# A change to a kernel

A Trainium2 kernel in raw Bass. Each change is traced through the code before it is run; then its result is given, and at the end why.

## The inputs

From the reference program:

~~~python
D_MODEL = 2048
BATCH = 1
SEQ = 256
DEPTH = 1
GDN_HEAD_DIM = 128
GDN_HEADS = D_MODEL // GDN_HEAD_DIM
GDN_WIDTH = GDN_HEADS * GDN_HEAD_DIM
CONV_K = 4
CHUNK = 64
SWA_HEAD_DIM = 64
SWA_Q_HEADS = D_MODEL // SWA_HEAD_DIM
SWA_KV_HEADS = SWA_Q_HEADS // 8
SWA_Q_WIDTH = SWA_Q_HEADS * SWA_HEAD_DIM
SWA_KV_WIDTH = SWA_KV_HEADS * SWA_HEAD_DIM
WINDOW = 128
N_BRANCH = 2
D_FF = 4 * D_MODEL
PROJ_SIZES = (3 * GDN_WIDTH, GDN_WIDTH, GDN_HEADS, GDN_HEADS, SWA_Q_WIDTH, SWA_KV_WIDTH, SWA_KV_WIDTH, N_BRANCH * D_MODEL)
D_IN = 3 * GDN_WIDTH + GDN_WIDTH + 2 * GDN_HEADS + SWA_Q_WIDTH + 2 * SWA_KV_WIDTH + N_BRANCH * D_MODEL
NORM_EPS = 1e-6
kernel_name = "hybrid_gdn_swa_gated_parallel_trunk"
_drawn_inputs = setup_inputs
def setup_inputs(seed: int = 0) -> dict:
    key = jax.random.key(seed)
    ks = jax.random.split(key, 16)
    f32 = jnp.float32
    nrm = lambda k, shape, scale: jax.random.normal(k, shape, f32) * scale
    dt = jnp.exp(jax.random.uniform(ks[5], (DEPTH, GDN_HEADS), f32, np.log(1e-3), np.log(1e-1)))
    return {
        "x": jax.random.normal(ks[0], (BATCH, SEQ, D_MODEL), f32),
        "norm1_g": 1.0 + nrm(ks[1], (DEPTH, D_MODEL), 0.02),
        "w_in": nrm(ks[2], (DEPTH, D_MODEL, D_IN), D_MODEL ** -0.5),
        "conv_w": nrm(ks[3], (DEPTH, CONV_K, 3 * GDN_WIDTH), CONV_K ** -0.5),
        "a_log": jnp.log(jax.random.uniform(ks[4], (DEPTH, GDN_HEADS), f32, 1.0, 16.0)),
        "dt_bias": dt + jnp.log(-jnp.expm1(-dt)),
        "gdn_norm_g": 1.0 + nrm(ks[6], (DEPTH, GDN_HEAD_DIM), 0.02),
        "attn_sinks": nrm(ks[7], (DEPTH, SWA_Q_HEADS), 0.5),
        "w_branch_gdn": nrm(ks[8], (DEPTH, GDN_WIDTH, D_MODEL), GDN_WIDTH ** -0.5),
        "w_branch_swa": nrm(ks[9], (DEPTH, SWA_Q_WIDTH, D_MODEL), SWA_Q_WIDTH ** -0.5),
        "w_out": nrm(ks[10], (DEPTH, D_MODEL, D_MODEL), D_MODEL ** -0.5),
        "norm2_g": 1.0 + nrm(ks[11], (DEPTH, D_MODEL), 0.02),
        "w_ff_up": nrm(ks[12], (DEPTH, D_MODEL, D_FF), D_MODEL ** -0.5),
        "w_ff_down": nrm(ks[13], (DEPTH, D_FF, D_MODEL), D_FF ** -0.5),
        "final_norm_g": 1.0 + nrm(ks[14], (D_MODEL,), 0.02),
    }
def setup_inputs(seed=0):
    import zlib
    import numpy as np
    out = dict(_drawn_inputs(seed))
    spreads = {}
    factors = {'norm1_g': 4.347,
     'gdn_norm_g': 8.0,
     'attn_sinks': 142.203,
     'norm2_g': 12.745,
     'final_norm_g': 21.416}
    for name, (base, spread) in spreads.items():
        noise = np.random.default_rng([zlib.crc32(name.encode()), seed]).standard_normal(out[name].shape)
        drawn = base * np.exp(spread * noise) if base else spread * noise
        out[name] = jnp.asarray(drawn.astype(out[name].dtype))
    for name, factor in factors.items():
        out[name] = (out[name] * factor).astype(out[name].dtype)
    return out
~~~

## The kernel

This version passes the check below. Parts that the changes do not touch are left out, as marked.

~~~python
from contextlib import ExitStack
import concourse.bass as bass
from concourse import mybir
import numpy as np
ALU = mybir.AluOpType
ACT = mybir.ActivationFunctionType
F32 = mybir.dt.float32
F32R = mybir.dt.float32r
AX_X = mybir.AxisListType.X
P = 128
T = 256
NT = T // P
# ... lines 13 to 15 left out
NB = 512
HG = 4
NG = 4
C = 64
NCH = T // C
U = NT * HG
HQ = 8
# ... lines 23 to 36 left out
CH_HALF = FF_UP * CPO + FF_DOWN * 2 * CPO
N_CHUNKS = CH_FF + 2 * CH_HALF
G, BETA, BHALF, K_OUT, Q_OUT, K_DEC, DCOL, CHDEC0, CHDEC1 = range(9)
M_AT, M_X, M_U, M_V, M_B0, M_B1, M_KQ = range(7)
ITEM_K, ITEM_Q, ITEM_V, ITEM_Z = range(4)
FRONT = {ITEM_K: 0, ITEM_Q: 1, ITEM_V: 25, ITEM_Z: 37}
BANK = {ITEM_K: 0, ITEM_Q: 2, ITEM_V: 2, ITEM_Z: 2}
TAPS = {ITEM_K: (0, 1, 2), ITEM_Q: (3, 5, 7), ITEM_V: (26, 28, 31)}
TANH = {ITEM_K: 3, ITEM_Q: 9, ITEM_V: 32}
SILU = {ITEM_K: 4, ITEM_Q: 10, ITEM_V: 33}
BACK = {ITEM_K: 10, ITEM_Q: 16, ITEM_V: 34}
# ... lines 48 to 56 stand in the diff
            return where.enter_context(nc.sbuf_tensor(name, shape, dt))
        def sem(name):
            return ctx.enter_context(nc.semaphore(name))
        masks = sb("masks_sb", [P, 5 * P + 12 * C])
        colp = sb("colp_sb", [P, 48 * 4 + 2 * KT + 3])
        rowp = sb("rowp_sb", [P, 128])
        stat = sb("stat", [P, 32])
        part = sb("part", [P, NT, 4])
        align = sb("align", [P, 208])
        raw = sb("raw", [P, RING, CK * NB])
        w_hi = sb("w_hi", [P, RING, CK * NB], F32R)
        w_lo = sb("w_lo", [P, RING, CK * NB], F32R)
        hT_hi = sb("hT_hi", [P, KT, T], F32R)
        hT_lo = sb("hT_lo", [P, KT, T], F32R)
        xres = sb("xres", [P, NT, D])
        kT = sb("kT", [P, 4, T])
        vs = sb("vs", [P, NT, 4 * C])
# ... lines 74 to 76 left out
        with ExitStack() as mixers:
            og_hi = sb("og_hi", [P, KT, T], F32R, mixers)
            og_lo = sb("og_lo", [P, KT, T], F32R, mixers)
            with ExitStack() as gdn:
                rawg = sb("rawg", [P, 4, NT, NB], where=gdn)
                cT = sb("cT", [P, HG, T], where=gdn)
# ... lines 83 to 86 left out
                zs = sb("zs", [P, HG, T], where=gdn)
                mats = sb("mats", [P, 7, U, C], where=gdn)
                solve = sb("solve", [P, U, 2, C], where=gdn)
                S = sb("S", [P, HG, P], where=gdn)
# ... lines 91 to 94 left out
            with ExitStack() as swa:
                os_hi = sb("os_hi", [P, KT, T], F32R, swa)
                os_lo = sb("os_lo", [P, KT, T], F32R, swa)
                gb = sb("gb", [P, NT, NB], where=swa)
                qfix = sb("qfix", [P, NT, NB], where=swa)
                qTs = sb("qTs", [P, 4, T], where=swa)
                kfix = sb("kfix", [P, T], where=swa)
                vfix = sb("vfix", [P, NT, C], where=swa)
                dist = sb("dist_sb", [P, 3 * P], where=swa)
                sbuf_s = sb("sbuf_s", [P, 2, 3 * P], where=swa)
                prob = sb("prob", [P, 2, 3 * P], where=swa)
                probT = sb("probT", [P, 2, 3 * P], where=swa)
                oS = sb("oS", [P, NT, NB], where=swa)
                slf = sb("slf", [P, 2, HQ], where=swa)
                r3 = sb("r3", [P, HQ, 3], where=swa)
                negm = sb("negm", [P, HQ, 2], where=swa)
                lsum = sb("lsum", [P, HQ, 2], where=swa)
                esink = sb("esink", [P, HQ, 2], where=swa)
        with ExitStack() as mlp:
            act_hi = sb("act_hi", [P, 32, T], F32R, mlp)
            act_lo = sb("act_lo", [P, 32, T], F32R, mlp)
# ... lines 116 to 119 left out
        J = ctx.enter_context(nc.psum_tensor("J", [P, 4, NB], F32))
        ident, tri, tri_swap, chunk_ones, ones = (masks[:, i * P:(i + 1) * P] for i in range(5))
        (tri64, eye64, low, upi, up, nlow1, nup1, *up_level) = (
            masks[:, 5 * P + i * C:5 * P + (i + 1) * C] for i in range(12))
# ... lines 124 to 175 left out
        dist_in, qfix_done, fix_done, q_T, qT_a, qT_d = (
            sem(n) for n in ("dist_in", "qfix_done", "fix_done", "q_T", "qT_a", "qT_d"))
        score_done, bias_done, max_link, negm_done, exps_done = (
            sem(n) for n in ("score_done", "bias_done", "max_link", "negm_done", "exps_done"))
        p_T, pT_copied, pv_done, l_link, oS_done = (sem(n) for n in ("p_T", "pT_copied", "pv_done", "l_link", "oS_done"))
# ... lines 181 to 187 left out
        def _(sp):
# ... lines 189 to 203 left out
            sp.dma_start(dist[:], dist_d).then_inc(dist_in, 16)
            stream(first_swa, OUT_FF * CPO // RING)
            sp.dma_start(fgain[:], fgain_d).then_inc(dist_in, 16)
# ... lines 207 to 212 left out
        def _(pe):
            mm, tr = nc.tensor.matmul, nc.tensor.transpose
# ... lines 215 to 254 left out
            def gdn_step(h, g):
# ... lines 256 to 265 left out
                for n in (ITEM_K, ITEM_Q, ITEM_V):
                    if h == BACK[n]:
# ... lines 268 to 271 left out
                        for t in range(NT):
                            for m in range(HG):
                                ins = tr(J[:, BANK[n] + t, m * P:(m + 1) * P], src[:, m, t * P:(t + 1) * P], ident)
                        ins.then_inc(back_T, 1)
                if h == TK or h == TQ:
# ... lines 277 to 279 left out
                    for t in range(NT):
                        for m in range(HG):
                            ins = tr(J[:, 2 * n + t, m * P:(m + 1) * P], src[:, t, m * P:(m + 1) * P], ident)
                    ins.then_inc(qk_T, 1)
                if h == ROWS:
                    pe.wait_ge(rows_rhs, 2 * g + 2)
                    pe.wait_ge(conv_tap, 9 * g + 6)
                    mm(J[:, 2], chunk_ones, mat(M_B0), start=True, stop=True)
                    mm(J[:, 3], chunk_ones, mat(M_B1), start=True, stop=True).then_inc(rows_done, 1)
                if h == KKQ:
# ... lines 290 to 292 left out
                    for bank in range(2):
                        for u in range(U):
                            t, hd = divmod(u, HG)
                            for ck in range(2):
                                c = 2 * t + ck
                                kc = kq[:, hd, c * P + ck * C:c * P + ck * C + C]
                                qc = kq[:, hd, c * P + (1 - ck) * C:c * P + (1 - ck) * C + C]
                                ins = mm(J[ck * C:ck * C + C, 2 + bank, u * C:(u + 1) * C], kc,
                                         qc if bank else kc, start=True, stop=True)
                    ins.then_inc(kkq_done, 1)
                def per_chunk(bank, lhs, rhs, done):
                    for u in range(U):
                        for ck in range(2):
                            r = slice(ck * C, ck * C + C)
                            ins = mm(J[r, bank, u * C:(u + 1) * C], lhs[r, u], rhs[r, u], start=True, stop=True)
# ... lines 308 to 330 left out
                for c in range(NCH):
                    t, ck = divmod(c, 2)
                    kr = slice(ck * C, ck * C + C)
                    if h == P1[c]:
# ... lines 335 to 337 left out
                        for hd in range(HG):
                            ins = mm(J[:, 0, hd * P:(hd + 1) * P], kq[:, hd, c * P:(c + 1) * P], S[:, hd],
                                     start=True, stop=True)
                        ins.then_inc(p1_done, 1)
                    if h == P2[c]:
# ... lines 343 to 345 left out
                        for hd in range(HG):
                            ins = mm(J[:, 1, hd * P:(hd + 1) * P], solve[kr, t * HG + hd].rearrange("p a c -> p (a c)"),
                                     RH[kr, hd * P:(hd + 1) * P], start=True, stop=True)
                        ins.then_inc(p2_done, 1)
                    if h == P3[c]:
                        pe.wait_ge(vo_done, NCH * g + (c + 1))
                        if c == 0:
                            pe.wait_ge(kdec_done, g + 1)
                        for hd in range(HG):
                            ins = mm(J[:, 2, hd * P:(hd + 1) * P], kn[kr, t, hd * P:(hd + 1) * P],
                                     VO[kr, hd * P:(hd + 1) * P], start=True, stop=True)
                        ins.then_inc(p3_done, 1)
                if h == OT:
                    pe.wait_ge(on_done, g + 1)
                    turn_group(qn, 0, o_T)
            def swa_step(h, j):
                if h == 3:
# ... lines 363 to 398 stand in the diff
                    pe.wait_ge(params_in, 48)
                    pe.wait_ge(wba_ready, 2)
                    for t in range(NT):
                        tok = slice(t * P, (t + 1) * P)
                        for kt in range(KT):
                            w = slice(kt * 32, (kt + 1) * 32)
                            o = J[:, 0, t * 32:(t + 1) * 32]
                            mm(o, hT_hi[:, kt, tok], wba_hi[:, w], start=(kt == 0), stop=False)
                            mm(o, hT_hi[:, kt, tok], wba_lo[:, w], start=False, stop=False)
                            ins = mm(o, hT_lo[:, kt, tok], wba_hi[:, w], start=False, stop=(kt == KT - 1))
                    ins.then_inc(ba_done, 1)
                if h == 32:
                    pe.wait_ge(g_ready, 3)
                    gall = sc[:, G].rearrange("p t h -> p (t h)")
                    for i, lhs in enumerate((tri, chunk_ones, tri_swap)):
                        mm(J[:, 1, i * 32:(i + 1) * 32], lhs, gall, start=True, stop=True)
                    mm(J[:, 1, 96:160], ones, sc[:, CHDEC0:CHDEC1 + 1].rearrange("p c t h -> p (c t h)"),
# ... lines 416 to 442 left out
            def kv_step(h):
                gdn_step(h, NG - 1)
                if h == 66:
                    pe.wait_ge(kv_a, 1)
                    pe.wait_ge(kv_d, 1)
                    for m in range(4):
                        for t in range(NT):
                            ins = tr(J[:, 2 + m // 2, (m % 2) * T + t * P:(m % 2) * T + (t + 1) * P],
                                     kdup[:, t, m * P:(m + 1) * P], ident)
# ... lines 452 to 510 left out
        def _(act):
            A = nc.scalar.activation
            def split(q, k):
# ... lines 514 to 519 left out
                A(w_hi[:, slot], raw[:, slot], ACT.Copy).then_inc(hi_ready, 1)
# ... lines 521 to 540 left out
            def squares(i, dst):
                w = slice(i * NB, (i + 1) * NB)
                for t in range(NT):
                    ins = A(dst[:, t, w], xres[:, t, w], ACT.Square, accum_out=part[:, t, i:i + 1])
# ... lines 545 to 559 left out
            def gdn_step(h, g):
# ... lines 561 to 566 left out
                for n in (ITEM_K, ITEM_Q, ITEM_V):
                    if h == FRONT[n]:
# ... lines 569 to 575 left out
                        for m in range(HG):
                            ins = A(dst[:, m], J[:, BANK[n] + m // 2, (m % 2) * T:(m % 2 + 1) * T], ACT.Copy,
# ... lines 578 to 583 left out
                for n, dst, dst3 in ((ITEM_K, kn, kn3), (ITEM_Q, qn, qn3)):
                    if h == BACK[n]:
                        act.wait_ge(back_T, 3 * g + (n + 1))
                        for u in range(U):
                            ins = A(dst3[:, u], J[:, BANK[n] + u // HG, (u % HG) * P:(u % HG + 1) * P], ACT.Square,
                                    accum_out=rg[:, 0 if n == ITEM_K else 1, u:u + 1])
                        ins.then_inc(nsq_done, 1)
                    if h == NORM[n]:
                        act.wait_ge(nr_done, 2 * g + (n + 1))
                        for u in range(U):
                            ins = A(dst3[:, u], J[:, BANK[n] + u // HG, (u % HG) * P:(u % HG + 1) * P], ACT.Copy,
                                    scale=rg[:, n, u:u + 1])
                        ins.then_inc(norm_done, 1)
                if h == TK:
                    act.wait_ge(qk_T, 2 * g + 1)
                    dst = kq[:, :, 0:T].rearrange("p h (a c) -> p h a c", a=4)[:, :, 0:4:3]
                    A(dst, J[:, 0].rearrange("p (h a c) -> p h a c", h=HG, a=2), ACT.Copy).then_inc(kq_a, 1)
                if h == TQ:
                    act.wait_ge(qk_T, 2 * g + 2)
                    for t in range(NT):
                        ins = A(kq[:, :, t * T + C:t * T + C + P], J[:, 2 + t].rearrange("p (h t) -> p h t", h=HG), ACT.Copy)
                    ins.then_inc(kq_a, 1)
                if h == ROWS:
                    act.wait_ge(arg_done, g + 1)
                    A(mat(M_X), mat(M_X), ACT.Exp)
                    A(mat(M_U), mat(M_U), ACT.Exp, scale=-1.0)
                    A(mat(M_B0), J[:, 3].rearrange("p (u c) -> p u c", u=U), ACT.Copy).then_inc(exp_done, 1)
                for lv in range(LEVELS):
                    if h == INV + 3 * lv:
                        act.wait_ge(vpass, LEVELS * g + (lv + 1))
                        A(mat(M_V), J[:, 0].rearrange("p (u c) -> p u c", u=U), ACT.Copy).then_inc(vcopy, 1)
                if h == QTM:
                    act.wait_ge(qt_done, g + 1)
                    for ck in range(2):
                        r = slice(ck * C, ck * C + C)
                        ins = A(solve[r, :, 1 - ck], J[r, 3].rearrange("p (u c) -> p u c", u=U), ACT.Copy)
                    ins.then_inc(qt_copied, 1)
                for c in range(NCH):
                    if h == P2[c]:
                        act.wait_ge(p2_done, NCH * g + (c + 1))
                        A(VO, J[:, 1], ACT.Copy).then_inc(vo_done, 1)
                for t in range(NT):
                    if h == P2[2 * t + 1] + 1:
                        act.wait_ge(o_done, NCH * g + (2 * t + 2))
                        for u in range(t * HG, (t + 1) * HG):
                            ins = A(cT2[:, u * P:(u + 1) * P], qn3[:, u], ACT.Square, accum_out=rg[:, 2, u:u + 1])
                        ins.then_inc(osq_done, 1)
                if h == OT:
                    for b in range(2):
                        act.wait_ge(og_f, 2 * g + (3 + b))
                        A(og_hi[:, bass.ds(g * HG + 2 * b, 2), :], cT[:, 2 * b:2 * b + 2], ACT.Copy).then_inc(og_hi_done, 1)
            def swa_step(h, j):
                if h == 0:
                    act.wait_ge(sq_d, 4)
                    act.wait_ge(sq_a, 4)
                    A(qfix[:], xres[:, :, bass.ds(j * NB, NB)], ACT.Copy).then_inc(qfix_done, 1)
# ... lines 640 to 658 stand in the diff
                        ins = A(os_hi[:, bass.ds(j * 4 + 2 * b, 2), :], J[:, b].rearrange("p (a t) -> p a t", a=2), ACT.Copy)
                    ins.then_inc(os_hi_done, 1)
            act.dma_start(masks[:, 0:P], masks_d[:, 0:P]).then_inc(ident_in, 16)
            act.dma_start(colp[:], colp_d).then_inc(colp_in, 16)
            act.wait_ge(colp_in, 16)
            for k in range(AHEAD):
                split(0, k)
                if k < 2:
                    turn(0, k)
            tb, e, l, ea = ba[:, 64:96], ba[:, 128:160], ba[:, 160:192], ba[:, 192:224]
            ba3 = ba[:, 0:64].rearrange("p (t b h) -> p t b h", t=NT, b=2)
            def decay_step(h):
                if h < 2 * 2 * 4 and h % 2 == 0:
                    i, t = divmod(h // 2, NT)
                    w = slice(i * NB, (i + 1) * NB)
                    act.wait_ge(x_in[i], 16)
                    A(nat1[:, t, w], xres[:, t, w], ACT.Square, accum_out=part[:, t, i:i + 1]).then_inc(ssq_x, 1)
                if h == 17:
                    act.wait_ge(params_in, 48)
                    A(wba_hi[:], w_ba_sb, ACT.Copy).then_inc(wba_ready, 1)
                if h == 20:
                    act.wait_ge(ba_link, 1)
                    A(tb.rearrange("p (t h) -> p t h", t=NT), ba3[:, :, 0], ACT.Tanh, scale=0.5)
                    A(ea, a_log, ACT.Exp).then_inc(ba_act, 1)
# ... lines 683 to 685 left out
                    A(e, e, ACT.Exp, scale=-1.0).then_inc(ba_act, 1)
                    act.wait_ge(ba_act, 3)
                    A(l, e, ACT.Ln, bias=1.0).then_inc(ba_act, 1)
                if h == 32:
                    act.wait_ge(decay_done, 1)
                    fl = lambda k: sc[:, k].rearrange("p t h -> p (t h)")
                    A(fl(K_OUT), J[:, 1, 0:32], ACT.Exp)
                    A(fl(DCOL), J[:, 1, 0:32], ACT.Copy)
                    A(fl(Q_OUT), J[:, 1, 64:96], ACT.Exp)
                    A(sc[:, CHDEC0:CHDEC1 + 1].rearrange("p c t h -> p (c t h)"), J[:, 1, 96:160], ACT.Exp).then_inc(ba_act, 1)
                    act.wait_ge(ba_link, 6)
                    A(fl(K_DEC), fl(K_DEC), ACT.Exp).then_inc(ba_act, 1)
# ... lines 698 to 702 left out
            def window(q0, jobs):
                for n in range(4):
                    def ops(n=n):
                        if isinstance(q0, int) and n == 0:
                            act.wait_ge(r_x, 3)
                        A(rawg[:, n, 0], acc[:, n % 2, 0], ACT.Copy, scale=row_scale(0, 0)).then_inc(rawg_a, 1)
# ... lines 709 to 713 left out
            def kv_step(h):
                gdn_step(h, NG - 1)
                if h == 66:
                    act.wait_ge(kv_T, 1)
                    for b in range(2):
                        ins = A(kT[:, 2 * b:2 * b + 2], J[:, 2 + b].rearrange("p (a t) -> p a t", a=2), ACT.Copy)
                    ins.then_inc(kT_done, 1)
            for n in range(5):
                def ops(n=n):
                    if n == 0:
                        act.wait_ge(front_T, 4 * NG - 3)
                        A(kdup[:, 0].rearrange("p (k d c) -> p k d c", k=4, d=2),
                          acc[:, 0, 0, 0:T].rearrange("p (k c) -> p k c", k=4).unsqueeze(2).broadcast_to([P, 4, 2, C]), ACT.Copy,
                          scale=row_scale(0, 0))
                        A(vs[:, 0], acc[:, 0, 0, T:2 * T], ACT.Copy, scale=row_scale(0, 0)).then_inc(kv_a, 1)
                    else:
                        A(xres[:, 0, (n - 1) * NB:n * NB], acc[:, n % 2, 0], ACT.Copy,
# ... lines 731 to 799 left out
        def _(dve):
            V = nc.vector
            tt, ts, stt = V.tensor_tensor, V.tensor_scalar, V.scalar_tensor_tensor
            def split(q, k):
# ... lines 804 to 807 left out
                tt(w_lo[:, slot], raw[:, slot], w_hi[:, slot].bitcast(F32), ALU.subtract).then_inc(lo_ready, 1)
# ... lines 809 to 826 left out
            def gdn_step(h, g):
                if h == 0:
# ... lines 829 to 832 left out
                    V.tensor_copy(cwg[:], conv_w[:, :, bass.ds(g * HG, HG), :]).then_inc(par_ready, 1)
# ... lines 834 to 839 left out
                for i, n, dst in ((0, ITEM_K, kn3), (1, ITEM_Q, qn3)):
                    if h == BACK[n] + 1:
                        dve.wait_ge(nsq_done, 2 * g + (i + 1))
                        f = (1.0, float(P))[i]
                        ts(rg[:, i], rg[:, i], f, 4 * EPS * f, ALU.mult, ALU.add).then_inc(nssq_done, 1)
                for n in (ITEM_K, ITEM_Q, ITEM_V):
# ... lines 846 to 857 left out
                    if h == SILU[n]:
                        dve.wait_ge(tanh_done, 4 * g + (n + 1))
                        dst, th = (qnT, vbT) if n == ITEM_Q else (cT[:], zs[:])
                        stt(out=dst, in0=th, scalar=1.0, in1=dst, op0=ALU.add, op1=ALU.mult).then_inc(silu_done, 1)
                if h == BACK[ITEM_V] + 1:
                    dve.wait_ge(back_T, 3 * g + 3)
                    for t in range(NT):
                        ins = tt(vb3[:, t * HG:(t + 1) * HG], J[:, 2 + t].rearrange("p (h e) -> p h e", h=HG),
                                 wide(scu(BHALF)[:, t * HG:(t + 1) * HG], P), ALU.mult)
                    ins.then_inc(vb_done, 1)
                if h == ROWS:
                    dve.wait_ge(rows_done, g + 1)
                    tt(mat(M_V), J[:, 2].rearrange("p (u c) -> p u c", u=U), wide(scu(DCOL), C), ALU.subtract).then_inc(x0_link, 1)
                    dve.wait_ge(x0_link, g + 1)
                    ts(mat(M_X), mat(M_V), 0.0, None, ALU.min)
                    ts(mat(M_U), mat(M_V), 0.0, None, ALU.max).then_inc(arg_done, 1)
                if h == TK:
                    dve.wait_ge(qk_T, 2 * g + 1)
                    dst = kq[:, :, T:2 * T].rearrange("p h (a c) -> p h a c", a=4)[:, :, 0:4:3]
                    V.tensor_copy(dst, J[:, 1].rearrange("p (h a c) -> p h a c", h=HG, a=2)).then_inc(kq_d, 1)
                if h == KKQ:
# ... lines 879 to 881 left out
                    tt(mat(M_V), kk, mat(M_V), ALU.mult)
                    tt(mat(M_AT), kk, mat(M_B1), ALU.mult)
                    tt(mat(M_KQ), kqp, mat(M_KQ), ALU.mult).then_inc(at_ready, 1)
                if h == KKQ + 1:
                    dve.wait_ge(at_ready, g + 1)
                    tt(mat(M_U), mat(M_AT), over(nup1, U), ALU.mult).then_inc(u0_ready, 1)
                    dve.wait_ge(u0_ready, 2 * g + 1)
                    tt(mat(M_U), mat(M_U), over(eye64, U), ALU.add).then_inc(u0_ready, 1)
                for lv in range(LEVELS):
                    if h == INV + 3 * lv + 1:
                        dve.wait_ge(zpass, LEVELS * g + (lv + 1))
                        tt(mat(M_X), mat(M_X), J[:, 1].rearrange("p (u c) -> p u c", u=U), ALU.subtract)
                        z = J[:, 0].rearrange("p (u c) -> p u c", u=U)
                        if lv < LEVELS - 1:
                            tt(mat(M_U), mat(M_U), z, ALU.subtract).then_inc(inv_done, 1)
                            continue
                        for ck in range(2):
                            r = slice(ck * C, ck * C + C)
                            ins = tt(solve[r, :, ck], mats[r, M_U], z[r], ALU.subtract)
                        ins.then_inc(inv_done, 1)
                        V.memset(S[:], 0.0).then_inc(s_ready, 1)
                for c in range(NCH):
                    t, ck = divmod(c, 2)
                    kr, qr = slice(ck * C, ck * C + C), slice((1 - ck) * C, (2 - ck) * C)
                    if h == P1[c]:
# ... lines 907 to 909 left out
                        for hd in range(HG):
                            ins = stt(out=RH[kr, hd * P:(hd + 1) * P], in0=J[kr, 0, hd * P:(hd + 1) * P],
                                      scalar=scg[kr, K_OUT, t, hd:hd + 1], in1=vb[kr, t, hd * P:(hd + 1) * P],
                                      op0=ALU.mult, op1=ALU.add)
                        ins.then_inc(rh_done, 1)
                    if h == P2[c]:
                        dve.wait_ge(vo_done, NCH * g + (c + 1))
                        for hd in range(HG):
                            ins = stt(out=qn[qr, t, hd * P:(hd + 1) * P], in0=J[qr, 0, hd * P:(hd + 1) * P],
                                      scalar=scg[qr, Q_OUT, t, hd:hd + 1], in1=VO[qr, hd * P:(hd + 1) * P],
                                      op0=ALU.mult, op1=ALU.add)
                        ins.then_inc(o_done, 1)
                    if h == P3[c]:
                        dve.wait_ge(p3_done, 3 * g + (c + 1))
                        dve.wait_ge(s_ready, NCH * g + (c + 1))
                        for hd in range(HG):
                            ins = stt(out=S[:, hd], in0=S[:, hd], scalar=scg[:, CHDEC0 + ck, t, hd:hd + 1],
                                      in1=J[:, 2, hd * P:(hd + 1) * P], op0=ALU.mult, op1=ALU.add)
                        ins.then_inc(s_ready, 1)
                if h == P2[-1] + 2:
                    dve.wait_ge(osq_done, 2 * g + 2)
                    ts(rg[:, 2], rg[:, 2], 4.0 / P, 4 * EPS, ALU.mult, ALU.add).then_inc(ossq_done, 1)
                if h == P2[-1] + 4:
                    dve.wait_ge(or_done, g + 1)
                    tt(qn3, qn3, wide(rg[:, 2], P), ALU.mult).then_inc(on_done, 1)
                if h == OT:
                    dve.wait_ge(o_T, g + 1)
                    for b in range(2):
# ... lines 938 to 940 left out
                        for a in range(2):
                            ins = stt(out=oo[:, :, a], in0=src[:, :, 1 - a], scalar=gdn_gain, in1=zz[:, :, a],
                                      op0=ALU.mult, op1=ALU.mult)
                        ins.then_inc(og_f, 1)
                    for b in range(2):
                        dve.wait_ge(og_hi_done, 2 * g + (b + 1))
                        heads = bass.ds(g * HG + 2 * b, 2)
                        tt(og_lo[:, heads, :], cT[:, 2 * b:2 * b + 2], og_hi[:, heads, :].bitcast(F32),
                           ALU.subtract).then_inc(og_lo_done, 1)
            def swa_step(h, j):
                if h == 0:
                    dve.wait_ge(kT_done, 1)
                    dve.wait_ge(kv_d, 1)
                    V.tensor_copy(kfix[:], kT[:, bass.ds(j, 1), :].rearrange("p a t -> p (a t)"))
                    V.tensor_copy(vfix[:], vs[:, :, bass.ds(j * C, C)])
                    V.tensor_copy(slf[:], rowp[:, 64:128].rearrange("p (a n) -> p a n", a=2)[:, :, bass.ds(j * HQ, HQ)]).then_inc(fix_done, 1)
# ... lines 957 to 988 stand in the diff
                    for b in range(2):
                        ins = tt(os_lo[:, bass.ds(j * 4 + 2 * b, 2), :], J[:, b].rearrange("p (a t) -> p a t", a=2),
                                 os_hi[:, bass.ds(j * 4 + 2 * b, 2), :].bitcast(F32), ALU.subtract)
                    ins.then_inc(os_lo_done, 1)
            def row_sums(k):
                dve.wait_ge(ssq_x, 4 * k + 8)
                V.tensor_reduce(stat[:, 0:2], part[:], AX_X, ALU.add).then_inc(sum_link, 1)
                dve.wait_ge(sum_link, k + 1)
                ts(stat[:, 0:2], stat[:, 0:2], 1.0 / D, EPS, ALU.mult, ALU.add).then_inc(sum_ready, 1)
            def turn_last(k, then=None):
                def job(h):
                    if h == 4 or h == 6:
# ... lines 1001 to 1016 left out
            def decay_step(h):
                if h == 15:
                    row_sums(0)
                if h == 17:
                    dve.wait_ge(wba_ready, 1)
                    tt(wba_lo[:], w_ba_sb, wba_hi[:].bitcast(F32), ALU.subtract).then_inc(wba_ready, 1)
                if h == 20:
                    dve.wait_ge(ba_done, 1)
                    for t in range(NT):
                        ins = ts(ba[:, t * 32:(t + 1) * 32], J[:, 0, t * 32:(t + 1) * 32], row_scale(0, t), None, ALU.mult)
                    ins.then_inc(ba_link, 1)
                    dve.wait_ge(ba_link, 1)
                    tt(a2.rearrange("p (t h) -> p t h", t=NT), ba3[:, :, 1], dt_bias.rearrange("p (t h) -> p t h", t=NT),
                       ALU.add).then_inc(ba_link, 1)
                    dve.wait_ge(ba_link, 2)
                    ts(mx, a2, 0.0, None, ALU.max).then_inc(ba_link, 1)
                    dve.wait_ge(ba_act, 4)
                    dve.wait_ge(ba_link, 3)
                    tt(mx, mx, l, ALU.add).then_inc(ba_link, 1)
                    dve.wait_ge(ba_link, 4)
                    stt(out=flat(G), in0=mx, scalar=-1.0, in1=ea, op0=ALU.mult, op1=ALU.mult).then_inc(g_ready, 1)
                    ts(flat(BETA), tb, 0.5, 0.5, ALU.mult, ALU.add)
                    ts(flat(BHALF), tb, 0.25, 0.25, ALU.mult, ALU.add).then_inc(ba_link, 1)
                    dve.wait_ge(g_ready, 1)
                    for ck in range(2):
                        ts(flat(CHDEC0 + ck), flat(G), chunk_sel[:, ck:ck + 1], None, ALU.mult).then_inc(g_ready, 1)
                if h == 32:
                    dve.wait_ge(ba_act, 5)
                    dve.wait_ge(ba_link, 5)
                    tt(flat(K_DEC), J[:, 1, 32:64], flat(DCOL), ALU.subtract).then_inc(ba_link, 1)
                    V.memset(S[:], 0.0).then_inc(og_f, 2)
                    stt(out=flat(K_OUT), in0=flat(K_OUT), scalar=-1.0, in1=flat(BETA), op0=ALU.mult, op1=ALU.mult
# ... lines 1049 to 1054 left out
            def window(q0, jobs):
                for n in range(4):
                    def ops(n=n):
                        if isinstance(q0, int) and n == 0:
                            dve.wait_ge(r_x, 3)
                        ts(rawg[:, n, 1], acc[:, n % 2, 1], row_scale(0, 1), None, ALU.mult).then_inc(rawg_d, 1)
# ... lines 1061 to 1065 left out
            for n in range(5):
                def ops(n=n):
                    if n == 0:
                        dve.wait_ge(front_T, 4 * NG - 3)
                        ts(kdup[:, 1].rearrange("p (k d c) -> p k d c", k=4, d=2),
                           acc[:, 0, 1, 0:T].rearrange("p (k c) -> p k c", k=4).unsqueeze(2).broadcast_to([P, 4, 2, C]),
                           row_scale(0, 1), None, ALU.mult)
                        ts(vs[:, 1], acc[:, 0, 1, T:2 * T], row_scale(0, 1), None, ALU.mult).then_inc(kv_d, 1)
                    else:
                        ts(xres[:, 1, (n - 1) * NB:n * NB], acc[:, n % 2, 1], row_scale(Q_SCALE, 1), None,
# ... lines 1076 to 1089 left out
            for j in range(4):
                q = j * 4 + OUT_MIX2 * 2
                def merge(j=j):
# ... lines 1093 to 1098 left out
                    tt(dst, dst, gb[:], ALU.add).then_inc(merged, 1)
# ... lines 1100 to 1149 left out
            dve.wait_ge(dist_in, 32)
# ... lines 1151 to 1157 left out
        def _(pool):
            tt, ts = nc.gpsimd.tensor_tensor, nc.gpsimd.tensor_scalar
            nc.gpsimd.memset(stat[:, 4:16], -0.5).then_inc(half_ready, 1)
            def row_factor(k):
                pool.wait_ge(sum_ready, k + 1)
                tt(stat[:, 16 + 2 * k:18 + 2 * k], stat[:, 0:2], stat[:, 4:6], ALU.pow).then_inc(r_x, 1)
# ... lines 1164 to 1166 left out
            for k, f in ((Q_SCALE, 0.125), (GATE_SCALE, 0.5)):
                ts(stat[:, 16 + 2 * k:18 + 2 * k], stat[:, 16:18], f, None, ALU.mult).then_inc(r_x, 1)
            def group(g):
                def power(i, wait, value, done):
                    pool.wait_ge(wait, value)
                    tt(rg[:, i], rg[:, i], stat[:, 8:16], ALU.pow).then_inc(done, 1)
                pool.wait_ge(par_ready, g + 1)
                tt(mat(M_B0), wide(scu(G), C), over(tri64, U), ALU.mult).then_inc(rows_rhs, 1)
                tt(mat(M_B1), wide(scu(BETA), C), over(eye64, U), ALU.mult).then_inc(rows_rhs, 1)
                power(0, nssq_done, 2 * g + 1, nr_done)
                pool.wait_ge(exp_done, g + 1)
                tt(mat(M_KQ), mat(M_X), over(upi, U), ALU.mult).then_inc(mask_done, 1)
                tt(mat(M_B1), mat(M_X), mat(M_B0), ALU.mult).then_inc(mask_done, 1)
                pool.wait_ge(mask_done, 5 * g + 2)
                tt(mat(M_B1), mat(M_B1), over(up, U), ALU.mult).then_inc(mask_done, 1)
                tt(mat(M_V), mat(M_U), over(low, U), ALU.mult).then_inc(mask_done, 1)
                power(1, nssq_done, 2 * g + 2, nr_done)
                pool.wait_ge(mask_done, 5 * g + 4)
                tt(mat(M_V), mat(M_V), wide(scu(BETA), C), ALU.mult).then_inc(mask_done, 1)
                pool.wait_ge(at_ready, g + 1)
                tt(mat(M_X), mat(M_V), over(nlow1, U), ALU.mult).then_inc(xu_link, 1)
                tt(mat(M_B0), mat(M_AT), over(up_level[0], U), ALU.mult).then_inc(bt_ready, 1)
                pool.wait_ge(xu_link, g + 1)
                tt(mat(M_X), mat(M_X), over(eye64, U), ALU.add).then_inc(x0_ready, 1)
                for lv in range(1, LEVELS):
                    if lv >= 2:
                        pool.wait_ge(vpass, LEVELS * g + (lv - 1))
                    tt(mat(M_B0 + lv % 2), mat(M_AT), over(up_level[lv], U), ALU.mult).then_inc(bt_ready, 1)
                    if lv == 1:
                        pool.wait_ge(qk_T, 2 * g + 1)
                        tt(kn3, kn3, wide(scu(K_DEC), P), ALU.mult).then_inc(kdec_done, 1)
# ... lines 1198 to 1282 left out
~~~

## The check

Each version is built for the chip and then run in the instruction-level simulator with its race detector on. The run must end, and the outputs must be finite and agree with the reference within bounds. A version can fail by a data race, a semaphore race, a deadlock, NaN or inf, wrong values, a read of memory that it has not written, or a refusal by the build. The simulator fills memory that was never written with NaN and refuses most reads of bytes that still belong to an earlier tile.

## Change 1, to the kernel above

~~~diff
--- before.py
+++ after.py
@@ -48,9 +48,8 @@
 NORM = {ITEM_K: 13, ITEM_Q: 19}
 ROWS, TK, TQ, KKQ, INV, QTM, OT = 11, 16, 21, 22, 25, 40, 63
 P1, P2, P3 = (40, 45, 50, 55), (42, 47, 52, 57), (44, 49, 54, None)
-SCORE = tuple(4 + 8 * s // 3 for s in range(8))
-PTURN = tuple(h + 5 for h in SCORE)
-PV = tuple(SCORE[s | 1] + 8 - (s + 1) % 2 for s in range(8))
+PAIRS = HQ // 2
+SCORE, EXPS, PTURN, PV = (4, 10, 16, 22), (6, 12, 18, 24), (10, 16, 22, 27), (16, 22, 27, 30)
 def hybrid_trunk(nc, x, weights, w_ba, colp_d, rowp_d, masks_d, dist_d, fgain_d, out):
     with ExitStack() as ctx:
         def sb(name, shape, dt=F32, where=ctx):
@@ -363,36 +362,42 @@
                     pe.wait_ge(qfix_done, j + 1)
                     pe.wait_ge(fix_done, j + 1)
                     turn_group(qfix, 0, q_T)
-                for s in range(HQ):
-                    r = slice((s % 2) * C, (s % 2) * C + C)
-                    pb = s % 2
-                    if h == SCORE[s]:
-                        if s == 0:
+                for i in range(PAIRS):
+                    if h == PV[i]:
+                        pe.wait_ge(pT_copied, PAIRS * j + (i + 1))
+                        pe.wait_ge(bias_done, PAIRS * j + min(i + 2, PAIRS))
+                        if i:
+                            pe.wait_ge(oS_done, PAIRS * j + i)
+                        for pb in range(2):
+                            o = J[:, pb, 3 * P:4 * P]
+                            mm(o[:, 0:C], probT[:, pb, 0:P], vfix[:, 0], start=True, stop=True)
+                            mm(o[:, C:P], probT[:, pb, P:2 * P], vfix[:, 0], start=True, stop=False)
+                            ins = mm(o[:, C:P], probT[:, pb, 2 * P:3 * P], vfix[:, 1], start=False, stop=True)
+                        ins.then_inc(pv_done, 1)
+                for i in range(PAIRS):
+                    if h == PTURN[i]:
+                        pe.wait_ge(exps_done, PAIRS * j + (i + 1))
+                        if i:
+                            pe.wait_ge(pT_copied, PAIRS * j + i)
+                        for pb in range(2):
+                            for b in range(3):
+                                ins = tr(J[:, 2 + pb, b * P:(b + 1) * P], prob[:, pb, b * P:(b + 1) * P], ident)
+                        ins.then_inc(p_T, 1)
+                for i in range(PAIRS):
+                    if h == SCORE[i]:
+                        if i == 0:
                             pe.wait_ge(qT_a, j + 1)
                             pe.wait_ge(qT_d, j + 1)
                             pe.wait_ge(fix_done, j + 1)
-                        if s >= 2:
-                            pe.wait_ge(bias_done, HQ * j + (s - 1))
-                        mm(J[:, pb, 0:P], qTs[r, s // 2, 0:P], kfix[r, 0:P], start=True, stop=True)
-                        mm(J[:, pb, P:3 * P], qTs[r, s // 2, P:T], kfix[r, 0:T], start=True,
-                           stop=True).then_inc(score_done, 1)
-                    if h == PTURN[s]:
-                        pe.wait_ge(exps_done, HQ * j + (s + 1))
-                        if s:
-                            pe.wait_ge(pT_copied, HQ * j + s)
-                        for i in range(3):
-                            ins = tr(J[:, 2, i * P:(i + 1) * P], prob[:, pb, i * P:(i + 1) * P], ident)
-                        ins.then_inc(p_T, 1)
-                    if h == PV[s]:
-                        pe.wait_ge(pT_copied, HQ * j + (s + 1))
-                        if s and s % 2 == 0:
-                            pe.wait_ge(oS_done, HQ // 2 * j + s // 2)
-                        o = J[:, 3, (s % 4) * P:(s % 4 + 1) * P]
-                        mm(o[:, 0:C], probT[:, pb, 0:P], vfix[:, 0], start=True, stop=True)
-                        mm(o[:, C:P], probT[:, pb, P:2 * P], vfix[:, 0], start=True, stop=False)
-                        mm(o[:, C:P], probT[:, pb, 2 * P:3 * P], vfix[:, 1], start=False, stop=True).then_inc(pv_done, 1)
+                        else:
+                            pe.wait_ge(bias_done, PAIRS * j + i)
+                        for pb in range(2):
+                            r = slice(pb * C, pb * C + C)
+                            mm(J[:, pb, 0:P], qTs[r, i, 0:P], kfix[r, 0:P], start=True, stop=True)
+                            ins = mm(J[:, pb, P:3 * P], qTs[r, i, P:T], kfix[r, 0:T], start=True, stop=True)
+                        ins.then_inc(score_done, 1)
                 if h == 31:
-                    pe.wait_ge(oS_done, HQ // 2 * (j + 1))
+                    pe.wait_ge(oS_done, PAIRS * (j + 1))
                     turn_group(oS, 0, oS_T)
             def decay_step(h):
                 if h == 19:
@@ -640,19 +645,22 @@
                 if h == 3:
                     act.wait_ge(q_T, j + 1)
                     A(qTs[:, 0:2], J[:, 0].rearrange("p (a t) -> p a t", a=2), ACT.Copy).then_inc(qT_a, 1)
-                for s in range(HQ):
-                    pb = s % 2
-                    if h == SCORE[s]:
-                        act.wait_ge(negm_done, HQ * j + (s + 1))
-                        if s >= 2:
-                            act.wait_ge(p_T, HQ * j + (s - 1))
-                        A(prob[:, pb, 0:P], sbuf_s[:, pb, 0:P], ACT.Exp, bias=negm[:, s, 0:1], accum_out=lsum[:, s, 0:1])
-                        A(prob[:, pb, P:3 * P], sbuf_s[:, pb, P:3 * P], ACT.Exp, bias=negm[:, s, 1:2],
-                          accum_out=lsum[:, s, 1:2])
-                        A(esink[:, s], negm[:, s], ACT.Exp, bias=slf[:, 1, s:s + 1]).then_inc(exps_done, 1)
-                    if h == PTURN[s]:
-                        act.wait_ge(p_T, HQ * j + (s + 1))
-                        A(probT[:, pb], J[:, 2, 0:3 * P], ACT.Copy).then_inc(pT_copied, 1)
+                for i in range(PAIRS):
+                    if h == EXPS[i]:
+                        act.wait_ge(negm_done, PAIRS * j + (i + 1))
+                        if i:
+                            act.wait_ge(p_T, PAIRS * j + i)
+                        for pb in range(2):
+                            s = 2 * i + pb
+                            A(prob[:, pb, 0:P], sbuf_s[:, pb, 0:P], ACT.Exp, bias=negm[:, s, 0:1], accum_out=lsum[:, s, 0:1])
+                            A(prob[:, pb, P:3 * P], sbuf_s[:, pb, P:3 * P], ACT.Exp, bias=negm[:, s, 1:2],
+                              accum_out=lsum[:, s, 1:2])
+                            ins = A(esink[:, s], negm[:, s], ACT.Exp, bias=slf[:, 1, s:s + 1])
+                        ins.then_inc(exps_done, 1)
+                for i in range(PAIRS):
+                    if h == PTURN[i]:
+                        act.wait_ge(p_T, PAIRS * j + (i + 1))
+                        A(probT[:], J[:, 2:4, 0:3 * P], ACT.Copy).then_inc(pT_copied, 1)
                 if h == 31:
                     act.wait_ge(oS_T, j + 1)
                     for b in range(2):
@@ -957,32 +965,37 @@
                 if h == 3:
                     dve.wait_ge(q_T, j + 1)
                     V.tensor_copy(qTs[:, 2:4], J[:, 1].rearrange("p (a t) -> p a t", a=2)).then_inc(qT_d, 1)
-                for s in range(HQ):
-                    pb = s % 2
-                    if h == SCORE[s]:
-                        dve.wait_ge(score_done, HQ * j + (s + 1))
-                        if s == 0:
+                for i in range(PAIRS):
+                    pair = slice(2 * i, 2 * i + 2)
+                    if h == SCORE[i]:
+                        dve.wait_ge(score_done, PAIRS * j + (i + 1))
+                        if i == 0:
                             dve.wait_ge(fix_done, j + 1)
                             dve.wait_ge(dist_in, 16)
-                        if s >= 2:
-                            dve.wait_ge(exps_done, HQ * j + (s - 1))
-                        stt(out=sbuf_s[:, pb], in0=dist[:], scalar=slf[:, 0, s:s + 1], in1=J[:, pb, 0:3 * P],
-                            op0=ALU.mult, op1=ALU.add).then_inc(bias_done, 1)
-                        dve.wait_ge(bias_done, HQ * j + (s + 1))
-                        V.tensor_reduce(r3[:, s], sbuf_s[:, pb].rearrange("p (a k) -> p a k", a=3), AX_X, ALU.max).then_inc(max_link, 1)
-                        dve.wait_ge(max_link, j * (2 * HQ) + (2 * s + 1))
-                        tt(r3[:, s, 1:2], r3[:, s, 1:2], r3[:, s, 2:3], ALU.max).then_inc(max_link, 1)
-                        dve.wait_ge(max_link, j * (2 * HQ) + (2 * s + 2))
-                        ts(negm[:, s], r3[:, s, 0:2], slf[:, 1, s:s + 1], -1.0, ALU.max, ALU.mult).then_inc(negm_done, 1)
-                    if h == PV[s] and s % 2:
-                        i, pair = s // 2, slice(s - 1, s + 1)
-                        dve.wait_ge(pv_done, HQ * j + (s + 1))
+                        else:
+                            dve.wait_ge(exps_done, PAIRS * j + i)
+                        for pb in range(2):
+                            ins = stt(out=sbuf_s[:, pb], in0=dist[:], scalar=slf[:, 0, 2 * i + pb:2 * i + pb + 1],
+                                      in1=J[:, pb, 0:3 * P], op0=ALU.mult, op1=ALU.add)
+                        ins.then_inc(bias_done, 1)
+                        dve.wait_ge(bias_done, PAIRS * j + (i + 1))
+                        V.tensor_reduce(r3[:, pair], sbuf_s[:].rearrange("p s (a k) -> p s a k", a=3), AX_X, ALU.max).then_inc(max_link, 1)
+                        dve.wait_ge(max_link, j * HQ + (2 * i + 1))
+                        tt(r3[:, pair, 1:2], r3[:, pair, 1:2], r3[:, pair, 2:3], ALU.max).then_inc(max_link, 1)
+                        dve.wait_ge(max_link, j * HQ + (2 * i + 2))
+                        for n in (2 * i, 2 * i + 1):
+                            ins = ts(negm[:, n], r3[:, n, 0:2], slf[:, 1, n:n + 1], -1.0, ALU.max, ALU.mult)
+                        ins.then_inc(negm_done, 1)
+                for i in range(PAIRS):
+                    pair = slice(2 * i, 2 * i + 2)
+                    if h == PV[i]:
+                        dve.wait_ge(pv_done, PAIRS * j + (i + 1))
                         tt(lsum[:, pair], lsum[:, pair], esink[:, pair], ALU.add).then_inc(l_link, 1)
                         dve.wait_ge(l_link, j * HQ + (2 * i + 1))
                         V.reciprocal(lsum[:, pair], lsum[:, pair]).then_inc(l_link, 1)
                         dve.wait_ge(l_link, j * HQ + (2 * i + 2))
-                        tt(oS[:, :, (s - 1) * C:(s + 1) * C].rearrange("p t (s c) -> p s t c", s=2),
-                           J[:, 3, (s - 1) % 4 * P:((s - 1) % 4 + 2) * P].rearrange("p (s t c) -> p s t c", s=2, t=NT),
+                        tt(oS[:, :, 2 * i * C:(2 * i + 2) * C].rearrange("p t (s c) -> p s t c", s=2),
+                           J[:, 0:2, 3 * P:4 * P].rearrange("p s (t c) -> p s t c", t=NT),
                            lsum[:, pair].unsqueeze(3).broadcast_to([P, 2, NT, C]), ALU.mult).then_inc(oS_done, 1)
                 if h == 31:
                     dve.wait_ge(os_hi_done, j + 1)
~~~

### Trace

1. Hunks in order.
- Constants: `SCORE, EXPS, PTURN, PV` now index 4 head pairs; `PAIRS = 4`.
- PE: order within a step is PV, PTURN, SCORE. PV output moves from bank 3 to `J[:, pb, 384:512]` (banks 0, 1). Transposes go to banks 2 and 3. Scores for pb 0 and 1 issue together into `J[:, pb, 0:384]`. Counts use `PAIRS * j`.
- ACT: exps move to `EXPS[i]`, both heads; one copy `J[:, 2:4, 0:384]` to `probT[:]`.
- DVE: bias, max, `negm` per pair; `oS` read from `J[:, 0:2, 384:512]`.

2. Program order for one j.
- PE: h3 turn; h4 S0; h10 T0, S1; h16 PV0, T1, S2; h22 PV1, T2, S3; h27 PV2, T3; h30 PV3; h31 turn.
- ACT: h6 E0; h10 C0; h12 E1; h16 C1; h18 E2; h22 C2; h24 E3; h27 C3.
- DVE: h4 B0; h10 B1; h16 B2, O0; h22 B3, O1; h27 O2; h30 O3. The SCORE loop precedes the PV loop.

3. Counts. `score_done`, `bias_done`, `negm_done`, `exps_done`, `p_T`, `pT_copied`, `pv_done`, `oS_done` each gain 4 per j, matching `PAIRS * j`. `max_link` gains 2 per pair, 8 per j, matching `j * HQ + (2 * i + 1)`; `l_link` likewise 8. Each is incremented by one engine. For j=3, i=3: `max_link` waits 31, 32, `oS_done` at h31 waits 16, the totals.

4. Deadlock? With j=0: T0 needs E0, which needs B0. S1 needs `bias_done>=1`. B1 needs S1 and E0. E1 needs `negm_done>=2` and `p_T>=1`. PV0 needs C0 and `bias_done>=2`. T1 needs E1, C0. S2 needs B1; B2 needs S2, E1; O0 needs PV0. PV1 needs C1, `bias_done>=3`, `oS_done>=1`: B2 and O0 depend only on earlier PE work. PV2 needs `bias_done>=4` (B3 needs S3, E2) and O1. PV3 needs C3, `min(5,4)=4`, O2. No cycle forms.

5. Banks 0 and 1 now hold scores and PV output at once. The Trainium skill, "PSUM — Partial Sum Buffer", states that two engines touching the same bank and quadrant at once collide, even at disjoint columns. Each PE write there is set against each DVE read.
- PV_i against bias read B_{i+1}: `pe.wait_ge(bias_done, PAIRS * j + min(i + 2, PAIRS))` closes it. B_{i+2} waits `score_done` for S_{i+2}, issued after PV_i; matmuls complete in program order.
- PV_i against O_{i-1}: `pe.wait_ge(oS_done, PAIRS * j + i)` closes it.
- S_i against B_{i-1}: `pe.wait_ge(bias_done, PAIRS * j + i)`.

6. Can O0 overlap S2? O0 reads `J[:, 0:2, 384:512]` after `pv_done>=1`, while PE follows PV0 with S2 into banks 0, 1, without an `oS_done` wait. On DVE at h16, B2 comes first: `dve.wait_ge(score_done, PAIRS * j + 3)`, so S2 is complete before O0 issues. The next PE write to those banks is PV1, behind `oS_done>=1`, and S3 follows that wait on PE. O1 at h22 follows B3's wait `score_done>=4`; PV2 waits `oS_done>=2`. O2 precedes PV3 through `oS_done>=3`; O3 precedes `turn_group(oS, 0, oS_T)` through `oS_done>=4`. All four reads are fenced on both sides.

7. Written-bits. Order in bank pb: S1, PV0, S2. In PV: `o[:, 0:C]` start and stop; `o[:, C:P]` start=True clears the bank's bits and sets columns 448:512; the third matmul adds onto them with nothing in between. S2's `start=True` clears bits only, so PV0's data in 384:512 stays for O0; S2 writes 0:384. PV's clears likewise leave score data, already consumed by step 5.

8. Row tiles. The score matmuls for pb=0 use partitions 0:64, for pb=1 64:128, now back to back. The Trainium skill, "PSUM — Partial Sum Buffer", warns that different row tiles may not write one bank together; here pb=0 writes bank 0 and pb=1 bank 1. `qTs[r, i]` equals the former `qTs[r, s // 2]` with `r` from `s % 2`.

9. Banks 2, 3. T_i writes columns 0:384 of each, 1536 bytes, inside a bank. It waits `pT_copied >= PAIRS * j + i` for i>0. T0 of j+1 follows PV3's wait on `pT_copied >= 4(j+1)` in PE order. C_i waits `p_T`, and reads a 2 x 384 pattern across two banks, fully written; DVE touches neither bank in `swa_step`. The Trainium skill, "Advanced Engine Details and Errata", says trn2 can read several banks in one instruction.

10. `probT` overwrite. C_{i+1} writes both halves that PV_i reads, with no `pv_done` wait. It waits `p_T >= i + 2`, raised by the last transpose of T_{i+1}. PV_i and T_{i+1} share steps 16, 22, 27, with PV issued first; a transpose is a matmul and completes in order, so PV_i has finished. For PV3, the next writer is C0 of j+1, behind T0 of j+1.

11. `prob` and `sbuf_s`. E_i waits `p_T >= PAIRS * j + i`, so T_{i-1} has read `prob`. E0 of j+1 follows ACT's own wait on `p_T` at C3. B_i waits `exps_done >= PAIRS * j + i` before overwriting `sbuf_s`. B0 of j+1 waits on S0 of j+1, behind T3's wait for `exps_done >= 4(j+1)`. The reduce of pair i-1 finished before E_{i-1} via `max_link`, `negm_done`.

12. Grouped increments. `bias_done`, `negm_done` and `exps_done` ride on the last instruction of a group on a strict FIFO queue, with independent outputs in each group. The DVE read-after-write links remain: `bias_done` before the reduce, two `max_link` waits, two `l_link` waits. O_i reads `lsum`, `esink` of pair i: E_i, `exps_done`, T_i, C_i, PV_i, `pv_done`.

13. Shapes. Reduce input `[P, 2, 3, 128]` to `r3[:, pair]` `[P, 2, 3]`. `r3[:, pair, 1:2]` is `[P, 2, 1]`. In O_i, `J[:, 0:2, 384:512]` as `p s t c` gives s=pb, t=0 from `o[:, 0:C]`, t=1 from `o[:, C:P]`; destination head `2i+s`, tile t; one PSUM input only. The values match the former layout.

14. Other users. PV0 has no `oS_done` wait; it follows the h31 wait of j-1, and S0's waits on `qT_a`, `qT_d` cover the h3 readers of banks 0, 1. `turn_group` is left out, as is any use of `J` or these semaphores elsewhere during these steps.

15. Forecast. No cycle, no miscounted wait and no unordered access appear in the printed lines. The riskiest new access is O_i's read of banks 0, 1 beside S_{i+2}, closed by `dve.wait_ge(score_done, PAIRS * j + (i + 1))` standing earlier in the same DVE step. Next is the `probT` overwrite, closed by `act.wait_ge(p_T, ...)` with PV issued before PTURN. The version is expected to pass; a race report is the likeliest alternative.

Verdict before the run: it passes the check (chance of passing: 84 in 100).

### Result

The version passed the check. It also gave the right result on a Trainium2 chip.

## Why change 1 passed

A near version failed with a data race:

~~~text
PsumBankConflict: PSUM bank conflict (core 0): DVE READ(J) and the earlier PE WRITE(J) both use PSUM bank 6, partitions 0-31, and nothing orders them: the earlier instruction is PE instruction #3945 and engine DVE is only synchronized with PE instructions through #3942.
Prior Instruction I-2983 :  PE Matmult out=[dt.float32@J_set+1280:[[2048, 128], [1, 128]]] in=[dt.float32@masks_sb_set:[[1408, 128], [1, 128]], dt.float32@prob_set+256:[[768, 128], [1, 128]]] start_tensor_calc=True stop_tensor_calc=True is_transpose=True tile_size=(128, 128) tile_position=(0, 0) 
[cut]
~~~

From that version to this one:

~~~diff
--- before.py
+++ after.py
@@ -366,8 +366,9 @@
                     if h == PV[i]:
                         pe.wait_ge(pT_copied, PAIRS * j + (i + 1))
+                        pe.wait_ge(bias_done, PAIRS * j + min(i + 2, PAIRS))
                         if i:
                             pe.wait_ge(oS_done, PAIRS * j + i)
                         for pb in range(2):
-                            o = J[:, 2 + pb, 3 * P:4 * P]
+                            o = J[:, pb, 3 * P:4 * P]
                             mm(o[:, 0:C], probT[:, pb, 0:P], vfix[:, 0], start=True, stop=True)
                             mm(o[:, C:P], probT[:, pb, P:2 * P], vfix[:, 0], start=True, stop=False)
@@ -967,15 +968,4 @@
                 for i in range(PAIRS):
                     pair = slice(2 * i, 2 * i + 2)
-                    if h == PV[i]:
-                        dve.wait_ge(pv_done, PAIRS * j + (i + 1))
-                        tt(lsum[:, pair], lsum[:, pair], esink[:, pair], ALU.add).then_inc(l_link, 1)
-                        dve.wait_ge(l_link, j * HQ + (2 * i + 1))
-                        V.reciprocal(lsum[:, pair], lsum[:, pair]).then_inc(l_link, 1)
-                        dve.wait_ge(l_link, j * HQ + (2 * i + 2))
-                        tt(oS[:, :, 2 * i * C:(2 * i + 2) * C].rearrange("p t (s c) -> p s t c", s=2),
-                           J[:, 2:4, 3 * P:4 * P].rearrange("p s (t c) -> p s t c", t=NT),
-                           lsum[:, pair].unsqueeze(3).broadcast_to([P, 2, NT, C]), ALU.mult).then_inc(oS_done, 1)
-                for i in range(PAIRS):
-                    pair = slice(2 * i, 2 * i + 2)
                     if h == SCORE[i]:
                         dve.wait_ge(score_done, PAIRS * j + (i + 1))
@@ -997,4 +987,15 @@
                             ins = ts(negm[:, n], r3[:, n, 0:2], slf[:, 1, n:n + 1], -1.0, ALU.max, ALU.mult)
                         ins.then_inc(negm_done, 1)
+                for i in range(PAIRS):
+                    pair = slice(2 * i, 2 * i + 2)
+                    if h == PV[i]:
+                        dve.wait_ge(pv_done, PAIRS * j + (i + 1))
+                        tt(lsum[:, pair], lsum[:, pair], esink[:, pair], ALU.add).then_inc(l_link, 1)
+                        dve.wait_ge(l_link, j * HQ + (2 * i + 1))
+                        V.reciprocal(lsum[:, pair], lsum[:, pair]).then_inc(l_link, 1)
+                        dve.wait_ge(l_link, j * HQ + (2 * i + 2))
+                        tt(oS[:, :, 2 * i * C:(2 * i + 2) * C].rearrange("p t (s c) -> p s t c", s=2),
+                           J[:, 0:2, 3 * P:4 * P].rearrange("p s (t c) -> p s t c", t=NT),
+                           lsum[:, pair].unsqueeze(3).broadcast_to([P, 2, NT, C]), ALU.mult).then_inc(oS_done, 1)
                 if h == 31:
                     dve.wait_ge(os_hi_done, j + 1)
~~~

The easiest break is the VectorE read of the PV output from a PSUM bank that TensorE writes again in the same step. Step 5 gave the rule: two engines on one bank and quadrant collide even at disjoint columns.

The near version put PV at `J[:, 2 + pb, 3 * P:4 * P]`, beside the transposes, and placed the `oS` read before the score block, so in that step only `pv_done` ordered it with TensorE. TensorE follows PV with `tr(J[:, 2 + pb, ...])`, which waits only on `exps_done` and `pT_copied`. I-2983 is that transpose: `prob_set+256` is `b = 2`, and `J_set+1280` is 2 × 512 + 256. TensorE instruction #3945 lies three past #3942, the third transpose after PV. The reader's own line is cut, but the message names a VectorE read of `J` in that bank, and the only such read printed in the near version's `swa_step` is `J[:, 2:4, 3 * P:4 * P]`, which the diff removes.

Here PV shares `J[:, 0:2]` with the scores. The transposes stay in `J[:, 2:4]`, which the `oS` read no longer touches. At steps 16 and 22 the `oS` read stands after `dve.wait_ge(score_done, PAIRS * j + (i + 1))` of the same step, so that step's scores are complete; steps 27 and 30 issue no scores. Later writes stand behind `pe.wait_ge(oS_done, PAIRS * j + i)` and, at step 31, `pe.wait_ge(oS_done, PAIRS * (j + 1))`. The added `pe.wait_ge(bias_done, PAIRS * j + min(i + 2, PAIRS))` keeps PV off the bias read; removing it alone was not run.

The trace in hindsight. The forecast was right. Step 6 decided it: the `score_done` wait ahead of the `oS` read fences the scores issued after PV, with step 5 closing PV against the bias reads. Step 14 rested on left-out lines (`turn_group`, other users of `J`), and the first trip's waits for `j = 0` after `kv_step` were not traced. The simulator pass settles that its race detector finds no conflict there or at the `probT` overwrite of step 10. The chip run gave the right result, which also covers the two-bank copy of step 9.

To carry over. When a change moves a matmul output into spare columns of a PSUM bank that TensorE also writes for other work, list every TensorE write to that bank before and after each ScalarE or VectorE read, and find a wait on both sides. Disjoint columns do not separate the accesses, and the order of blocks within one step can be what supplies the wait.
